# A change to a kernel

A Trainium2 kernel in Tile. Each change is traced through the code before it is run; then its result is given, and at the end why.

## The inputs

From the reference program:

~~~python
D_MODEL = 2048
BATCH = 1
SEQ = 256
DEPTH = 1
D_RET = 3 * D_MODEL // 8
D_MLSTM = 3 * D_MODEL // 8
D_S5 = D_MODEL // 4
D_MIX = D_RET + D_MLSTM + D_S5
RET_V_DIM = 128
RET_QK_DIM = 64
RET_HEADS = D_RET // RET_V_DIM
MLSTM_DIM = 128
MLSTM_HEADS = D_MLSTM // MLSTM_DIM
MLSTM_CONV = 4
S5_GROUP_CH = 16
S5_GROUPS = D_S5 // S5_GROUP_CH
S5_STATE = 64
D_FF = 5632
FFN_CONV = 3
CHUNK = 128
ROPE_BASE = 10000.0
EPS = 1e-6
D_IN = 2 * RET_HEADS * RET_QK_DIM + 2 * D_RET + 4 * D_MLSTM + 2 * MLSTM_HEADS + D_S5
kernel_name = "hybrid_retention_mlstm_s5_convffn"
_first_inputs = setup_inputs
_narrow_inputs = setup_inputs
~~~

The reference program's inputs, by name, type and shape:

~~~text
x: float32 [1, 256, 2048]
norm1_w: float32 [1, 2048]
w_in: float32 [1, 2048, 5900]
mlstm_conv_w: float32 [1, 4, 1536]
mlstm_conv_b: float32 [1, 1536]
mlstm_gate_b: float32 [1, 12]
ret_gn_w: float32 [1, 768]
mlstm_gn_w: float32 [1, 768]
s5_A_re: float32 [1, 32, 64]
s5_A_im: float32 [1, 32, 64]
s5_log_step: float32 [1, 32]
s5_B_re: float32 [1, 32, 64, 16]
s5_B_im: float32 [1, 32, 64, 16]
s5_C_re: float32 [1, 32, 16, 64]
s5_C_im: float32 [1, 32, 16, 64]
s5_D: float32 [1, 512]
s5_glu_w: float32 [1, 512, 512]
s5_glu_b: float32 [1, 512]
w_out: float32 [1, 2048, 2048]
norm2_w: float32 [1, 2048]
ffn_w_up: float32 [1, 2048, 11264]
ffn_conv_w: float32 [1, 3, 11264]
ffn_conv_b: float32 [1, 11264]
ffn_w_down: float32 [1, 5632, 2048]
final_norm_w: float32 [2048]
~~~

## The kernel

This version passes the check below. Parts that the changes do not touch are left out, as marked.

~~~python
import math
from contextlib import ExitStack
import numpy as np
import concourse.bass as bass
import concourse.tile as tile
from concourse import mybir
from concourse._compat import with_exitstack
F32 = mybir.dt.float32
F32R = mybir.dt.float32r
I32 = mybir.dt.int32
AF = mybir.ActivationFunctionType
ALU = mybir.AluOpType
T = 256
DM = 2048
KT = DM // 128
H6 = 6
DFF = 5632
NFF = DFF // 128
EPS = 1e-6
CH = 1024
_PP = {}
_n = 0
# ... lines 23 to 26 left out
NPP = _n
NP0 = _PP["n2"][0]
QK_ORDER = [0, 6, 1, 7, 2, 8, 3, 9, 4, 10, 5, 11]
@with_exitstack
def kernel_body(ctx: ExitStack, tc: tile.TileContext, a: dict, out: bass.AP):
    nc = tc.nc
    ADD, SUB, MUL, MAX = ALU.add, ALU.subtract, ALU.mult, ALU.max
    const = ctx.enter_context(tc.tile_pool(name="const", bufs=1))
    tiny = ctx.enter_context(tc.tile_pool(name="tiny", bufs=1))
    wraw = ctx.enter_context(tc.tile_pool(name="wraw", bufs=4))
    whi = ctx.enter_context(tc.tile_pool(name="whi", bufs=4))
    wlo = ctx.enter_context(tc.tile_pool(name="wlo", bufs=3))
    p2 = ctx.enter_context(tc.tile_pool(name="p2", bufs=47))
    p1 = ctx.enter_context(tc.tile_pool(name="p1", bufs=25))
    ps_a = ctx.enter_context(tc.tile_pool(name="ps_a", bufs=4, space=bass.MemoryType.PSUM))
    ps_m = ctx.enter_context(tc.tile_pool(name="ps_m", bufs=1, space=bass.MemoryType.PSUM))
    uid = [0]
    def name(p):
        uid[0] += 1
        return f"{p}_{uid[0]}"
    def s2(dt=F32):
        return p2.tile([128, 512], dt, tag="s2", name=name("s2"))
    def s1(dt=F32):
        return p1.tile([128, 256], dt, tag="s1", name=name("s1"))
    def acc_t():
        if not auto[0]:
            need("acc")
            room["acc"] -= 1
        return reuse("acc", ps_a.tile([128, 512], F32, tag="acc", name=name("acc")), 4)
    def mis_t():
        return reuse("mis", ps_m.tile([128, 512], F32, tag="mis", bufs=2, name=name("mis")), 2)
    def tn(shape, dt=F32):
        n = name("t")
        return tiny.tile(list(shape), dt, tag=n, name=n)
    def tp(shape, dt=F32):
        n = int(np.prod(shape[1:]))
        return tiny.tile(list(shape), dt, tag=f"tmp{n}", bufs=10, name=name("tp"))
# ... lines 64 to 67 left out
    def lat():
        return "dve", clk.dve + 0.1
    def after(t):
        return "dve", max(x[3] for x in wrote[t.tensor.name]) + 0.1
    def finish(gen):
        while True:
            try:
                next(gen)
            except StopIteration as e:
                return e.value
    def free(ap):
        return int(np.prod(ap.shape[1:]))
    HOP = {("dve", "dve"): 0.127, ("dve", "act"): 0.13, ("dve", "pe"): 0.26, ("act", "dve"): 0.13,
# ... lines 81 to 83 left out
    def span(ap):
        dims = list(ap.ap)
        lo = ap.offset % dims[0][0] if dims[0][0] else ap.offset
        return ap.tensor.name, lo, lo + sum((n - 1) * abs(st_) for st_, n in dims[1:]) + 1
# ... lines 88 to 104 left out
    def landed(ap, at):
        key, lo, hi = span(ap)
        wrote.setdefault(key, []).append((lo, hi, "dma", at))
    def last(key):
        return max([x[3] for tab in (wrote, was_read) for x in tab.get(key, ())], default=0.0)
    slots = {}
    def reuse(tag, ap, bufs):
        key = ap.tensor.name
        old = slots.setdefault(tag, [])
        if len(old) >= bufs:
            first = min(old, key=last)
            old.remove(first)
            was_read[key] = [(0, 1 << 30) + x[2:] for tab in (wrote, was_read) for x in tab.get(first, ())]
        old.append(key)
        return ap
# ... lines 120 to 141 left out
    FUNCS = {AF.Silu: "s", AF.Exp: "e", AF.Gelu_apprx_tanh: "g", AF.Tanh: "sg"}
    class Act:
        @staticmethod
        def copy(o, i):
            run("act", 0.09 + 0.00083 * free(o), [o], [i])
            return nc.scalar.copy(o, i)
        @staticmethod
        def activation(o, i, fn, **kw):
            have_fn = FUNCS.get(fn)
            if have_fn and clk.table not in have_fn:
                clk.table = have_fn[0]
                clk.act += 1.283
            run("act", 0.19 + 0.00083 * free(o), [o], [i] + list(kw.values()))
            return nc.scalar.activation(o, i, fn, **kw)
    class Pool:
        @staticmethod
        def __getattr__(fn):
            real = getattr(nc.gpsimd, fn)
            def go(o, *args, **kw):
                n = free(o)
                if fn == "tensor_tensor":
                    c = 0.3 + 0.1645 * n if kw["op"] == ALU.pow else 0.4 + 0.0021 * n
                else:
                    c = 0.4 + 0.00083 * n
                run("pool", c, [o], args + tuple(kw.values()))
                return real(o, *args, **kw)
            return go
        def scalar_tensor_tensor(self, o, x, s, y, op0, op1):
            z = tp(o.shape)
            if op0 == MUL:
                self.tensor_scalar(z, x, s, 0.0, op0=MUL, op1=ADD)
            else:
                self.tensor_scalar(z, x, 1.0, s, op0=MUL, op1=ADD)
            self.tensor_tensor(o, z, y, op=op1)
    V, S, G = Vec(), Act(), Pool()
    def mm(o, lhsT, rhs, start, stop, par=1):
        fast = lhsT.dtype == F32R
        c = max(free(o) / 2400.0, 0.107) * (1 if fast else 4 if free(o) > 64 else 2) / par
        run("pe", c, [o], [lhsT, rhs])
        nc.tensor.matmul(o, lhsT=lhsT, rhs=rhs, start=start, stop=stop)
    def tr(o, i, ident):
        run("pe", 0.11, [o], [i, ident])
        nc.tensor.transpose(o, i, ident)
    hi_tasks, lo_tasks = [], []
    room = {"mis": 2, "pair": 1, "half": 0, "acc": 4, "s4": 8}
    def take(key, n=1):
        return "obj", lambda: room[key] >= n
    def grab(key, n=1):
        yield take(key, n)
        room[key] -= n
        times = sorted(last(k) for k in slots.get(key, ()))
        if len(times) == {"mis": 2, "pair": 1}[key]:
            yield "pe", times[n - 1] + 0.2
    def need(key, n=1):
        while room[key] < n:
            clk.pe += 0.25
            pump()
    def add(gen, hi=False):
        (hi_tasks if hi else lo_tasks).append([gen, ("dve", 0.0)])
    def step(lst, t):
        try:
            t[1] = next(t[0])
        except StopIteration:
            lst.remove(t)
    def pump(slack=None, until=None):
        lim = clk.pe + (SLACK if slack is None else slack) if until is None else until
        at_most = 0.8 if slack is None else slack
        while True:
            soon = None
            for lst in (hi_tasks, lo_tasks):
                for t in lst:
# ... lines 213 to 217 left out
                    elif kind == "act":
                        ok = at <= clk.dve and clk.act < clk.pe + at_most
                    else:
                        ok = at <= clk.dve
                        if not ok:
                            soon = at if soon is None else min(soon, at)
                    if ok and (lst is hi_tasks or clk.dve < lim):
                        step(lst, t)
                        break
# ... lines 227 to 229 left out
            else:
                if soon is not None and soon <= lim:
                    clk.dve = soon
                    continue
                return
    def drain():
        while hi_tasks or lo_tasks:
            n = len(hi_tasks) + len(lo_tasks)
            was = [t[1] for t in hi_tasks + lo_tasks]
            pump(1e9)
            if was == [t[1] for t in hi_tasks + lo_tasks]:
                clk.pe += 0.5
    pp0 = const.tile([128, NP0], F32, name="pp0")
    pp1 = const.tile([128, NPP - NP0], F32, name="pp1")
    ident = const.tile([128, 128], F32, name="ident")
    onesm = const.tile([128, 128], F32, name="onesm")
    def P(key, i=None, j=None):
        lo, hi = _PP[key]
        pp = pp0
        if lo >= NP0:
            pp, lo, hi = pp1, lo - NP0, hi - NP0
        if i is None:
            return pp[:, lo:hi]
        return pp[:, lo + i:lo + (i + 1 if j is None else j)]
    items = []
    def add_stream(ap, n, step=CH):
        first = len(items)
        for c in range(0, n, step):
            items.append(([ap[:, c:min(c + step, n)]], min(step, n - c)))
        return first
    NS = 4
    items += [([a["wu"][:, 512 * i:512 * (i + 1)]], 512) for i in range(NS)]
    add_stream(a["wu"][:, NS * 512:], (KT - NS) * 512)
    NU = len(items)
# ... lines 264 to 270 left out
    LATE = 6
# ... lines 272 to 288 left out
    LD, LH, LL = 5, 3, 2
    SLACK = 0.35
    HP = 300
    auto = [False]
    later, loaded = [], set()
    def have(*tiles):
        return "obj", lambda: all(t.tensor.name in loaded for t in tiles)
    def loads_to(i):
        while nxt[0] <= min(i, len(items) - 1):
# ... lines 298 to 301 left out
            else:
                t = reuse("wr", wraw.tile([128, CH], F32, tag="wr", name=f"wr{j}"), 4)
            for i, z in enumerate(ap):
                nc.sync.dma_start(out=t[:, i * n // len(ap):(i + 1) * n // len(ap)], in_=z)
            if not auto[0]:
                free_at = max([x[3] for x in was_read.get(t.tensor.name, ())], default=0.0)
                clk.dma = max(clk.dma, free_at + 1.3) + n / 703.0
                landed(t, clk.dma + 0.91)
            if later:
                dst, src = later.pop(0)
                nc.sync.dma_start(out=dst, in_=src)
                clk.dma += free(dst) / 703.0
                landed(dst, clk.dma + 0.91)
# ... lines 315 to 317 left out
    def highs_to(i):
        while nxt[1] <= min(i, len(items) - 1):
            j = nxt[1]
            loads_to(j)
            n = items[j][1]
            h = reuse("wh", whi.tile([128, CH], F32R, tag="wh", name=f"wh{j}"), 4)
            S.copy(h[:, :n], raw[j][:, :n])
            high[j] = h
            nxt[1] += 1
    def lows_to(i):
        while nxt[2] <= min(i, len(items) - 1):
            j = nxt[2]
            highs_to(j)
            n = items[j][1]
            t, h = raw.pop(j), high.pop(j)
            l = reuse("wl", wlo.tile([128, CH], F32R, tag="wl", name=f"wl{j}"), 3)
            V.tensor_tensor(l[:, :n], t[:, :n], h[:, :n], op=SUB)
            split[j] = (h, l)
            ready[j] = clk.dve + 0.26
            nxt[2] += 1
    def chunk(i, back=0):
        if auto[0]:
            with tc.high_priority(offset=HP):
                loads_to(i + LD)
                highs_to(i + LH)
                lows_to(i + LL)
        else:
            loads_to(i + LD)
            highs_to(i + LH - back)
            lows_to(i + LL - back)
        return split.pop(i)
    neg_half = const.tile([128, 12], F32, name="neg_half")
    neg_one = const.tile([128, 16], F32, name="neg_one")
    def rsqrt_(q, shape):
        z = tn(shape)
        G.tensor_tensor(z, q, neg_half[:, :int(np.prod(shape[1:]))].rearrange(
            "p (a b) -> p a b", a=shape[1]) if len(shape) > 2 else neg_half[:, :shape[1]], op=ALU.pow)
        return z
    def exp_steps(E, r, x, shape, lo=-87.0, hi=88.0):
        c, n, f, p = [tn(shape) if E is V else tp(shape) for _ in range(4)]
        ni = tn(shape, I32) if E is V else tp(shape, I32)
        yield E.tensor_scalar(c, x, lo, hi, op0=MAX, op1=ALU.min)
        yield E.tensor_scalar(n, c, 1.4426950408889634, 12582912.0, op0=MUL, op1=ADD)
# ... lines 361 to 368 left out
    def exp_(x, shape):
        r = tn(shape)
        for _ in exp_steps(G, r, x, shape):
            pass
        return r
    sq_acc = {}
    def add_square(key, src):
        n = src.shape[-1]
        if key not in sq_acc:
            sq_acc[key] = s2() if n > T else s1()
            S.activation(sq_acc[key], src, AF.Square)
        else:
            sq = s2() if n > T else s1()
            S.activation(sq, src, AF.Square)
            V.tensor_tensor(sq_acc[key], sq_acc[key], sq, op=ADD)
    def norm_scale(key):
        q = tn([128, 2])
        sq = sq_acc[key]
        n = sq.shape[-1] // T
        yield "pe", clk.dve + 0.1
        yield from grab("mis")
        ps = mis_t()
        for t in range(2):
            for i in range(n):
                mm(ps[:, t:t + 1], lhsT=sq[:, i * T + t * 128:i * T + (t + 1) * 128], rhs=onesm[:, 0:1],
                   start=(i == 0), stop=(i == n - 1))
        yield "dve", clk.pe + 0.2
        V.tensor_scalar(q, ps[:, 0:2], 1.0 / DM, EPS, op0=MUL, op1=ADD)
        yield lat()
        r = rsqrt_(q, [128, 2])
        yield after(r)
        yield have(*([ident, rot] if key == 1 else []))
        dg = s1()
        for t in range(2):
            V.tensor_scalar(dg[:, t * 128:(t + 1) * 128], ident, r[:, t:t + 1], None, op0=MUL)
        yield "pe", clk.dve + 0.1
        mm(ps[:, T:], lhsT=onesm, rhs=dg, start=True, stop=True)
        yield "dve", clk.pe + 0.2
        bc = const.tile([128, T], F32, tag="rbc", name=f"rbc{key}")
        S.copy(bc, ps[:, T:])
        room["mis"] += 1
        return r, bc
    def split_scaled(dst, src, scale):
        S.activation(dst[:, :T], src, AF.Copy, scale=scale)
        V.scalar_tensor_tensor(dst[:, T:], src, scale, dst[:, :T], op0=MUL, op1=SUB)
    def fm_part(ps, hl, ks, k0, acts, nk, swap=False):
        h, l = hl
        ws = [(k, slice((k - k0) * 128, (k - k0 + 1) * 128)) for k in ks]
        def highs():
            for k, w in ws:
                mm(ps, lhsT=h[:, w], rhs=acts[k], start=(k == 0), stop=(swap and k == nk - 1))
        def lows():
            for k, w in ws:
                mm(ps[:, T:], lhsT=l[:, w], rhs=acts[k][:, :T], start=False, stop=(not swap and k == nk - 1))
        for part in (lows, highs) if swap else (highs, lows):
            part()
    def fm_tile(first, acts, nk=KT):
        ps = acc_t()
        per = CH // 128
        for c in range(0, nk, per):
            fm_part(ps, chunk(first + c // per), range(c, min(c + per, nk)), c, acts, nk, swap=bool(c // per % 2))
            if not auto[0]:
                pump()
        return ps
    def fm_sum(ps):
        b = s1()
        S.copy(b, ps[:, T:])
        t = s1()
        V.tensor_tensor(t, ps[:, :T], b, op=ADD)
        return t
    def fm_evac(ps, kind="acc"):
        yield "dve", clk.pe + 0.1
        b = s1()
        S.copy(b, ps[:, T:])
        yield "dve", clk.act + 0.1
        t = s1()
        V.tensor_tensor(t, ps[:, :T], b, op=ADD)
        room[kind] += 1
        yield lat()
        return t
    def tm_tile(i, evac):
        first, n = st_tm[i], tm_cols[i]
        ps = [acc_t(), acc_t()]
        for k in range(KT):
            if k % 2 == 0:
                h, l = chunk(first + k // 2)
            w = slice((k % 2) * n, (k % 2 + 1) * n)
            for t in range(2):
                xh = xs[k][:, t * 128:(t + 1) * 128]
                xl = xs[k][:, T + t * 128:T + (t + 1) * 128]
                mm(ps[t][:, :n], lhsT=xh, rhs=h[:, w], start=(k == 0), stop=False)
                mm(ps[t][:, :n], lhsT=xh, rhs=l[:, w], start=False, stop=False)
                mm(ps[t][:, :n], lhsT=xl, rhs=h[:, w], start=False, stop=(k == KT - 1))
            if k % 2 == 1:
                pump()
        def task():
            yield "dve", clk.pe + 0.1
            for t in range(2):
                evac(t, ps[t])
                room["acc"] += 1
        add(task(), hi=True)
        pump()
    mix = {}
    st = {}
    def keep_up():
        return "dve", clk.pool
    sh5 = [128, 16]
    def s5_exps():
        step_, arg, mag = [tn(sh5) for _ in range(3)]
        yield from exp_steps(V, step_, P("ls"), sh5)
        st["step"] = step_
        yield V.tensor_tensor(arg, P("are"), step_, op=MUL)
        yield from exp_steps(V, mag, arg, sh5)
        st["mag"] = mag
    def s5_den():
        ar, ai = P("are"), P("aim")
        den, t1 = [tn(sh5) for _ in range(2)]
        G.tensor_tensor(den, ar, ar, op=MUL)
        G.tensor_tensor(t1, ai, ai, op=MUL)
        G.tensor_tensor(den, den, t1, op=ADD)
        G.tensor_tensor(den, den, neg_one, op=ALU.pow)
        return den
    def s5_params(den):
        sh = sh5
        yield "obj", lambda: "step" in st
        th = tn(sh)
        G.tensor_tensor(th, P("aim"), st["step"], op=MUL)
        c2 = math.floor((2.0 * math.pi - 6.28125) * 2.0 ** 20) / 2.0 ** 20
        c3 = 2.0 * math.pi - 6.28125 - c2
        k, ph, z, s, v = [tn(sh) for _ in range(5)]
        G.tensor_scalar(k, th, 1.0 / (2.0 * math.pi), 12582912.0, op0=MUL, op1=ADD)
        G.tensor_scalar(k, k, 1.0, -12582912.0, op0=MUL, op1=ADD)
        for i, c in enumerate((6.28125, c2, c3)):
            G.scalar_tensor_tensor(ph, k, -c, ph if i else th, op0=MUL, op1=ADD)
        G.tensor_scalar(ph, ph, 0.125, None, op0=MUL)
        yield keep_up()
        G.tensor_tensor(z, ph, ph, op=MUL)
        G.tensor_scalar(s, z, -1 / 5040, None, op0=MUL)
        G.tensor_scalar(v, z, 1 / 40320, None, op0=MUL)
        for cs, cc in ((1 / 120, -1 / 720), (-1 / 6, 1 / 24), (None, -0.5)):
# ... lines 509 to 511 left out
            yield keep_up()
        vs = tn([128, 2, 16])
        G.scalar_tensor_tensor(vs[:, 1], s, 1.0, ph, op0=ADD, op1=MUL)
        G.tensor_scalar(vs[:, 0], v, 1.0, 1.0, op0=MUL, op1=ADD)
        yield keep_up()
        def square(vs):
            w, o = tp([128, 2, 16]), tn([128, 2, 16])
            G.tensor_tensor(w, vs, vs[:, 1:2].to_broadcast([128, 2, 16]), op=MUL)
            G.tensor_scalar(o[:, 0], w[:, 1], -2.0, 1.0, op0=MUL, op1=ADD)
            G.tensor_scalar(o[:, 1], w[:, 0], 2.0, None, op0=MUL)
            return o
# ... lines 523 to 528 left out
        ar, ai = P("are"), P("aim")
        xr_, xi_, t1, t2, fr, fi = [tn(sh) for _ in range(6)]
        G.tensor_tensor(xr_, mag, v, op=MUL)
        G.tensor_tensor(xi_, mag, s, op=MUL)
# ... lines 533 to 546 left out
        yield have(*braw)
        frb = fr[:, :, None].to_broadcast([128, 16, 32])
        fib = fi[:, :, None].to_broadcast([128, 16, 32])
        br, bi = [b.rearrange("p (j c) -> p j c", j=16) for b in braw]
        o, tmp = [s2(), s2()], [s2(), s2()]
        v3 = "p (j c) -> p j c"
        for i, (b0, b1) in enumerate(((br, bi), (bi, br))):
            V.tensor_tensor(o[i].rearrange(v3, j=16), b0, frb, op=MUL)
            V.tensor_tensor(tmp[i].rearrange(v3, j=16), b1, fib, op=MUL)
            yield "dve", 0
        for i, op in enumerate((SUB, ADD)):
            V.tensor_tensor(o[i], o[i], tmp[i], op=op)
        yield "dve", 0
        yield have(cr, ci, ident)
        ncr = s2()
        S.activation(ncr, cr, AF.Copy, scale=-1.0)
        S.activation(ci, ci, AF.Copy, scale=-1.0)
        yield "pe", clk.dve + 0.2
        bt = []
        for i in range(2):
            yield from grab("mis")
            ps = mis_t()
            for c in range(4):
                tr(ps[:, c * 128:(c + 1) * 128], o[i][:, c * 128:(c + 1) * 128], ident)
            b = s2()
            S.copy(b, ps)
# ... lines 573 to 582 left out
        def double(cv, sv, js, n, m):
            er, ei = turn[m]
            erb = er[:, js][:, :, None].to_broadcast([128, n, m])
            eib = ei[:, js][:, :, None].to_broadcast([128, n, m])
            tw = [s1()[:, 0:n * m].rearrange("p (j c) -> p j c", j=n) for _ in range(2)]
            pairs = ((cv, sv, SUB), (sv, cv, ADD))
            for (src, oth, op), w in zip(pairs, tw):
# ... lines 590 to 595 left out
        for m in (2, 4, 8, 16):
            yield from double(cv, sv, slice(0, 16), 16, m)
            yield lat()
        ct, sn = [], []
        for c in range(4):
            js = slice(4 * c, 4 * c + 4)
            for lst, src in ((ct, cv), (sn, sv)):
                d = s2()
# ... lines 604 to 606 left out
        for m in (32, 64):
            for c in range(4):
                yield from double(ct[c], sn[c], slice(4 * c, 4 * c + 4), 4, m)
        st.update(cr=cr, nci=ci, ncr=ncr, ct=ct, sn=sn, er=turn[128][0], ei=turn[128][1])
    u_sb, y_sb = {}, {}
    def s4():
        return p4.tile([128, 1024], F32, tag="s4", name=name("s4"))
    bu = {}
    def s5_inputs():
        yield "obj", lambda: "bt" in st
        for c in range(4):
# ... lines 618 to 620 left out
            while room["pair"] < 1 or room["mis"] < 2:
                yield "obj", lambda: room["pair"] >= 1 and room["mis"] >= 2
            yield from grab("pair")
            yield from grab("mis", 2)
            pj = reuse("pair", ps_m.tile([128, 1024], F32, tag="pair", name=name("pj")), 1)
            banks = [mis_t(), mis_t(), pj[:, :512], pj[:, 512:]]
            for i in range(2):
                for e in range(4):
                    r = slice(32 * e, 32 * e + 32)
                    mm(banks[e][:, i * T:(i + 1) * T], lhsT=st["bt"][i][r, c * 128:(c + 1) * 128], rhs=u[r, :],
                       start=True, stop=True, par=4)
            bu[c] = banks[:2], [pj], clk.pe + 0.2
    def s5_group(c):
# ... lines 634 to 636 left out
        for pr in range(2):
            j0 = 4 * c + 2 * pr
            yield "obj", lambda: c in bu and room["s4"] >= 4 and "busy" not in st
            st["busy"] = True
            room["s4"] -= 4
            yield "dve", bu[c][2]
            m1, m2 = s4(), s4()
            v4 = "p (e a t) -> p e a t"
            for m, tab in ((m1, ct), (m2, sn)):
                yield "dve", 0
                for i, b in enumerate(bu[c][pr]):
                    n = b.shape[-1]
                    e = n // 512
                    V.tensor_tensor(m[:, i * n:(i + 1) * n].rearrange(v4, e=e, a=4), b.rearrange(v4, e=e, a=4),
                                    tab[:, 2 * pr + i * e:2 * pr + (i + 1) * e, None, :].to_broadcast([128, e, 4, 128]),
                                    op=MUL)
            room["pair" if pr else "mis"] += 1 if pr else 2
# ... lines 654 to 659 left out
            V.tensor_tensor(zv[:, :, 1], mv[0][:, :, 1], mv[1][:, :, 0], op=SUB)
            mags = [st["mag"][:, j0 + e:j0 + e + 1].to_broadcast([128, 128]) for e in range(2)]
            for i in range(2):
                for e in range(2):
                    w = slice((2 * e + i) * 128, (2 * e + i + 1) * 128)
                    V.tensor_tensor_scan(z[:, w], mags[e], zi[:, w], 0.0, op0=MUL, op1=ADD)
                yield "dve", 0
            yield lat()
            end = z[:, 127:512:128].rearrange("p (e i) -> p e i", e=2)
            ta, tb = tp([128, 2, 2]), tp([128, 2, 2])
            V.tensor_tensor(ta, end, st["er"][:, j0:j0 + 2][:, :, None].to_broadcast([128, 2, 2]), op=MUL)
            V.tensor_tensor(tb, end, st["ei"][:, j0:j0 + 2][:, :, None].to_broadcast([128, 2, 2]), op=MUL)
            yield lat()
            V.tensor_tensor(ta[:, :, 0], ta[:, :, 0], tb[:, :, 1], op=SUB)
            V.tensor_tensor(ta[:, :, 1], ta[:, :, 1], tb[:, :, 0], op=ADD)
            yield lat()
            for i in range(2):
                for e in range(2):
                    w = slice(512 + (2 * e + i) * 128, 512 + (2 * e + i + 1) * 128)
                    V.tensor_tensor_scan(z[:, w], mags[e], zi[:, w], ta[:, e, i:i + 1], op0=MUL, op1=ADD)
                yield "dve", 0
# ... lines 681 to 683 left out
            for n, tab in ((n1, ct), (n2, sn)):
                no = n.rearrange("p (e i c t) -> p e i c t", e=2, i=2, c=2)
                for e in range(2):
                    V.tensor_tensor(no[:, e], zo[:, e],
                                    tab[:, 2 * pr + e][:, None, None, :].to_broadcast([128, 2, 2, 128]), op=MUL)
                yield "dve", 0
            prods += [(n1, n2, 0), (n1, n2, 512)]
# ... lines 691 to 695 left out
        terms = (("cr", 0, 0), ("ncr", 1, T), ("nci", 1, 0), ("nci", 0, T))
        for i, (w, which, half) in enumerate(terms):
            for e in range(4):
                j = 4 * c + e
                o = prods[e][2] + half
                mm(y[32 * e:32 * e + 32, :T], lhsT=st[w][:, j * 32:(j + 1) * 32], rhs=prods[e][which][:, o:o + T],
                   start=(i == 0), stop=(i == 3), par=4)
        room["s4"] += 4
        yield "dve", clk.pe + 0.2
        yv = s1()
        V.scalar_tensor_tensor(yv, u_sb[c], P("sd", c), y[:, :T], op0=MUL, op1=ADD)
        room["mis"] += 1
        y_sb[c] = yv
    def s5_gelu():
        gs, gl = [], []
        hgb = tn([128, 4])
        V.tensor_scalar(hgb, P("gb"), 0.5, None, op0=MUL)
        for c in range(4):
            yield "obj", lambda: len(y_sb) > max(c, 2)
            g = s1()
            S.activation(g, y_sb[c], AF.Gelu_apprx_tanh)
            d = s2(F32R)
# ... lines 718 to 723 left out
    def glu_evac(f, ps):
        z = yield from fm_evac(ps, "mis")
        t = s1()
        S.activation(t, z, AF.Tanh, bias=st["hgb"][:, f:f + 1], scale=0.5)
        yield "dve", clk.act + 0.1
        o = s1()
        V.scalar_tensor_tensor(o, t, 1.0, st["g"][f], op0=ADD, op1=MUL)
        d = s2(F32R)
        S.activation(d[:, :T], o, AF.Copy, scale=0.5)
        yield "dve", clk.act + 0.1
        V.scalar_tensor_tensor(d[:, T:], o, 0.5, d[:, :T], op0=MUL, op1=SUB)
        mix[12 + f] = d
    def head_norm(o_sb, gate, gw, base, extra=None):
        mv = tn([128, 2, 6, 2])
        bs = tn([128, 2, 6, 6])
        for t in range(2):
            for h in range(6):
# ... lines 741 to 751 left out
        G.tensor_scalar(q, mv[:, :, :, 1] if extra is None else q, 1.0, EPS, op0=MUL, op1=ADD)
        r = rsqrt_(q, sh)
        if extra is not None:
            G.tensor_tensor(r, r, extra, op=MUL)
        nb = tn(sh)
        G.scalar_tensor_tensor(nb, mv[:, :, :, 0], -1.0, r, op0=MUL, op1=MUL)
        yield after(nb)
        for half in range(2):
            for t in range(2):
                for h in range(3 * half, 3 * half + 3):
                    yield "act", clk.dve if h == 0 else 0
                    x = o_sb[t, half][:, (h % 3) * 128:(h % 3 + 1) * 128]
                    S.activation(x, x, AF.Identity, scale=r[:, t, h:h + 1], bias=nb[:, t, h:h + 1])
        for half in range(2):
            yield "obj", lambda: (1, half) in gate
# ... lines 767 to 774 left out
            for hh in range(3):
# ... lines 776 to 778 left out
                for t in range(2):
                    tr(ps[:, t * 128:(t + 1) * 128], o_sb[t, half][:, hh * 128:(hh + 1) * 128], ident)
                yield "dve", clk.pe + 0.2
                d = s2(F32R)
                S.activation(d[:, :T], ps[:, :T], AF.Copy, scale=gw[:, h:h + 1])
                yield "dve", clk.act + 0.1
                V.scalar_tensor_tensor(d[:, T:], ps[:, :T], gw[:, h:h + 1], d[:, :T], op0=MUL, op1=SUB)
# ... lines 786 to 788 left out
    def rotate(ps, i):
        q = yield from fm_evac(ps)
        yield "obj", lambda: "cosr" in st
        sw = s1()
        for b in range(4):
            o = b ^ 1
            S.copy(sw[32 * b:32 * b + 32, :], q[32 * o:32 * o + 32, :])
        t1 = s1()
        V.tensor_tensor(t1, q, st["cosr"], op=MUL)
        yield "dve", clk.act + 0.1
        V.tensor_tensor(sw, sw, st["sinr"], op=MUL)
        yield lat()
        V.tensor_tensor(t1, t1, sw, op=ADD)
        rqk[i] = t1
    rv, rg, mvx, mo = {}, {}, {}, {}
    def ret_heads():
        yield "obj", lambda: len(rqk) == 6 and (1, 1) in rv
        dec, o_sb, sd = [], {}, {}
        for h in range(6):
# ... lines 808 to 811 left out
        def scores(hp):
# ... lines 813 to 815 left out
            for lo, hi, kc, q0 in ((0, 256, 0, 0), (256, 384, 1, 128)):
                for e in range(2):
                    r = slice(64 * e, 64 * e + 64)
                    mm(pss[e][:, lo:hi], lhsT=rqk[3 + hp][r, kc * 128:(kc + 1) * 128], rhs=rqk[hp][r, q0:],
                       start=True, stop=True, par=2)
            yield "dve", clk.pe + 0.2
            for e in range(2):
# ... lines 823 to 828 left out
        for half in range(2):
# ... lines 830 to 834 left out
            for i in range(3):
                h = half * 3 + i
                w = slice(i * 128, (i + 1) * 128)
                mm(po[0][:, w], lhsT=sd[h][:, 0:128], rhs=rv[0, half][:, w], start=True, stop=True)
                mm(po[1][:, w], lhsT=sd[h][:, 128:256], rhs=rv[0, half][:, w], start=True, stop=False)
                mm(po[1][:, w], lhsT=sd[h][:, 256:384], rhs=rv[1, half][:, w], start=False, stop=True)
            yield "dve", clk.pe
            for t in range(2):
# ... lines 843 to 848 left out
    def gates():
# ... lines 850 to 852 left out
        f = gt[:, :, 6:12]
        lf, e = tn(sh), tn(sh)
        G.tensor_scalar(lf, f, 0.0, None, op0=ALU.min)
        G.scalar_tensor_tensor(e, lf, 2.0, f, op0=MUL, op1=SUB)
        e = exp_(e, sh)
        z, z2, p = [tn(sh) for _ in range(3)]
        G.tensor_scalar(z, e, 1.0, 2.0, op0=MUL, op1=ADD)
        yield after(z)
        V.reciprocal(z, z)
        G.tensor_tensor(z, z, e, op=MUL)
        G.tensor_tensor(z2, z, z, op=MUL)
# ... lines 864 to 866 left out
        G.scalar_tensor_tensor(p, p, 1.0, z, op0=ADD, op1=MUL)
# ... lines 868 to 872 left out
        for t in range(2):
            tr(ps[:6, t * 128:(t + 1) * 128], gt[:, t, 0:6], ident)
            tr(ps[:6, T + t * 128:T + (t + 1) * 128], lf[:, t, :], ident)
        g = s2()
        S.copy(g[:6, :], ps[:6, :])
        room["mis"] += 1
        yield "dve", clk.act + 0.1
        fc, am, mx, mxs = s1(), s1(), s1(), s1(F32R)
        nc.gpsimd.memset(mxs[0:38, :].bitcast(F32), 0.0)
        one = onesm[0:6, 0:1].to_broadcast([6, T])
        V.tensor_tensor_scan(fc[:6, :], one, g[:6, T:], 0.0, op0=MUL, op1=ADD)
        yield lat()
# ... lines 885 to 889 left out
        S.copy(mxs[0:6, :], mx[:6, :])
        sel = tn([38, 6], F32R)
        V.tensor_tensor(sel, ident[0:38, 0:6], ident[0:38, 32:38], op=ADD)
        yield "pe", clk.dve + 0.2
        yield from grab("mis")
        ps = mis_t()
        for t in range(2):
            tr(ps[:, t * 8:t * 8 + 6], am[:6, t * 128:(t + 1) * 128], ident[:6, :6])
            tr(ps[:, 16 + t * 8:16 + t * 8 + 6], fc[:6, t * 128:(t + 1) * 128], ident[:6, :6])
        yield "dve", clk.pe + 0.2
        V.tensor_tensor(mxs[32:38, :], mx[:6, :], mxs[0:6, :].bitcast(F32), op=SUB)
        asb = tn([128, 2, 6])
        V.tensor_copy(asb, ps[:, 0:16].rearrange("p (t h) -> p t h", t=2)[:, :, 0:6])
        nm = tn([128, 2, 6])
        V.tensor_scalar(nm, ps[:, 16:32].rearrange("p (t h) -> p t h", t=2)[:, :, 0:6], -1.0,
                        0.5 * math.log(128.0), op0=MUL, op1=ADD)
# ... lines 906 to 910 left out
    def conv_task(ps, taps, w, bias, rbc):
        t = yield from fm_evac(ps)
        V.tensor_tensor(t, t, rbc, op=MUL)
        yield "dve", clk.dve + 0.1
        y = s1()
        S.activation(y, t, AF.Identity, scale=w[:, taps - 1:taps], bias=bias)
        yield "dve", clk.act + 0.1
        for d in range(1, taps):
            V.scalar_tensor_tensor(y[:, d:], t[:, :T - d], w[:, taps - 1 - d:taps - d], y[:, d:], op0=MUL, op1=ADD)
            yield lat()
        return y
    def qk_task(ps, i):
        yield have(pp1)
        y = yield from conv_task(ps, 4, P("cw", 4 * i, 4 * i + 4), P("cb", i), st["rbc"])
        S.activation(y, y, AF.Silu)
        mq[i] = y
    def ml_heads():
        o_sb, wt = {}, {}
        den = tn([128, 2, 6])
        yield "obj", lambda: "mx" in st and 0 in mq and 6 in mq
        mask = s2()
        later.append((mask[:, :384], a["mask"]))
        yield have(mask)
        for half in range(2):
            for i in range(3):
                h = half * 3 + i
                yield "obj", lambda: "mx" in st and len(mq) == 12
                yield "pe", clk.dve
                yield from grab("mis", 2)
                pm, pq = mis_t(), mis_t()
                one = st["sel"][:, h:h + 1].to_broadcast([38, 128])
                mm(pm[:, 0:256], lhsT=one, rhs=st["mx"][:38, :], start=True, stop=True)
                mm(pm[:, 256:384], lhsT=one, rhs=st["mx"][:38, 128:], start=True, stop=True)
                mm(pq[:, 0:256], lhsT=mq[6 + h][:, 0:128], rhs=mq[h], start=True, stop=True)
                mm(pq[:, 256:384], lhsT=mq[6 + h][:, 128:256], rhs=mq[h][:, 128:], start=True, stop=True)
                yield "dve", clk.pe - 0.5
                w = s2()
# ... lines 948 to 958 left out
            for i in range(3):
                h = half * 3 + i
                w = slice(i * 130, i * 130 + 129)
                v0, v1 = mvx[0, half][:, w], mvx[1, half][:, w]
                mm(po[0][:, w], lhsT=wt[h][:, 0:128], rhs=v0, start=True, stop=True)
                mm(po[1][:, w], lhsT=wt[h][:, 128:256], rhs=v0, start=True, stop=False)
                mm(po[1][:, w], lhsT=wt[h][:, 256:384], rhs=v1, start=False, stop=True)
            yield "dve", clk.pe + 0.2
            for t in range(2):
# ... lines 968 to 973 left out
        yield "dve", clk.act + 0.1
        c = tn([128, 2, 6])
        V.scalar_tensor_tensor(c, den, -1.0, den, op0=MUL, op1=MAX)
        yield lat()
# ... lines 978 to 980 left out
        yield lat()
        hg = tn([128, 6])
        V.tensor_scalar(hg, P("mgn"), 0.5, None, op0=MUL)
        yield from head_norm(o_sb, mo, hg, 6, extra=c)
    phase1 = ExitStack()
    p4 = phase1.enter_context(tc.tile_pool(name="p4", bufs=8))
# ... lines 987 to 989 left out
    nc.gpsimd.memset(onesm, 1.0)
    nc.scalar.activation(tn([128, 1]), onesm[:, 0:1], AF.Square)
    nc.gpsimd.memset(neg_half, -0.5)
    nc.gpsimd.memset(neg_one, -1.0)
    clk.dma += 0.15
    warm = mis_t()
    for _ in range(9):
        mm(warm[:, :128], lhsT=onesm, rhs=onesm, start=True, stop=True)
    clk.pe = 4.8
    xr, xat = [None] * 8, {}
    def load_x(k, n):
        c = k // 2
        if xr[c] is None:
            xr[c] = s2()
        w = slice((k % 2) * T, (k % 2 + n) * T)
        nc.sync.dma_start(out=xr[c][:, w], in_=a["x"][c][:, w])
        clk.dma += 0.37 * n
        for i in range(n):
            xat[k + i] = clk.dma + 0.91
        landed(xr[c][:, w], clk.dma + 0.91)
# ... lines 1010 to 1022 left out
    def u_evac(f, ps):
        t = yield from fm_evac(ps, "acc" if f < 2 else "half")
        room["pair"] += f == 3
        yield "obj", lambda: "rbc" in st
        V.tensor_tensor(t, t, st["rbc"], op=MUL)
        u_sb[f] = t
    def first_norm():
        r, bc = yield from norm_scale(1)
        rh = tn([128, 2])
        V.tensor_scalar(rh, r, 0.5, None, op0=MUL)
        for i in range(2):
            V.tensor_tensor(rot[:, i * T:(i + 1) * T], rot[:, i * T:(i + 1) * T], bc, op=MUL)
        st.update(r=r, rh=rh, rbc=bc, cosr=rot[:, :T], sinr=rot[:, T:])
    xs, ups = [], [acc_t(), acc_t()]
    room["pair"] -= 1
    pair = reuse("pair", ps_m.tile([128, 1024], F32, tag="pair", name=name("u")), 1)
# ... lines 1039 to 1041 left out
    def square():
        c = len(sqs)
        sq = s2()
        S.activation(sq, xr[c], AF.Square)
        if c > 0:
            V.tensor_tensor(sqs[0], sqs[0], sq, op=ADD)
        sqs.append(sq)
    exps = s5_exps()
    def fill(n):
        for _ in range(n):
            next(exps, None)
    for j, ks in enumerate(kts):
        fill(3 if j < 2 else 6)
        pump(until=max(last(raw[j].tensor.name), xat[ks[-1]]))
        if j > 1:
            highs_to(j)
        for k in ks:
            d = s2(F32R)
            S.activation(d[:, :T], xr[k // 2][:, (k % 2) * T:(k % 2 + 1) * T], AF.Copy, scale=P("n1", k))
            xs.append(d)
        if j > 1:
# ... lines 1063 to 1069 left out
        if j + 4 == NU:
            rot = s2()
            raws = [s2() for _ in range(4)]
            later += [(ident, a["ident"]), (rot, a["rot"])]
            later += [(raws[i], a["s5b" if i < 2 else "s5c"][i % 2]) for i in range(4)]
            later += [(pp1, a["pp"][:, NP0:])]
            st["raws"] = raws
        if j >= NU - 6 and len(sqs) < 8:
            square()
        hl = split.pop(j)
        for i, k in enumerate(ks):
            o = [slice(i * 512 + f * 128, i * 512 + (f + 1) * 128) for f in range(4)]
            for f in range(4):
                mm(ups[f], lhsT=hl[0][:, o[f]], rhs=xs[k], start=(k == 0), stop=False)
            for f in range(4):
                mm(ups[f][:, T:], lhsT=hl[1][:, o[f]], rhs=xs[k][:, :T], start=False, stop=(k == KT - 1))
    def squares():
        while len(sqs) < 8:
            square()
            yield "dve", clk.act + 0.1
        sq_acc[1] = sqs[0]
        yield from first_norm()
    for f in range(4):
        add(u_evac(f, ups[f]), hi=True)
    add(squares(), hi=True)
    for i in range(6):
        add(rotate(fm_tile(st_fm[4 + i], xs), i), hi=True)
    while "r" not in st:
        clk.pe += 0.25
        pump()
    r1, r1h = st["r"], st["rh"]
    def gated(fn, dst, half, sc):
        def f(t, ps):
            d = s2()
            S.activation(d[:, :384], ps[:, :384], fn, scale=sc[:, t:t + 1])
            dst[t, half] = d
        return f
    def rv0_evac(t, ps):
        if t == 0:
            st["gt"] = tn([128, 2, 12])
        V.scalar_tensor_tensor(st["gt"][:, t, :], ps[:, 0:12], r1[:, t:t + 1], P("gate"), op0=MUL, op1=ADD)
        rv[t, 0] = s2()
        S.activation(rv[t, 0][:, :384], ps[:, 12:396], AF.Copy, scale=r1[:, t:t + 1])
        st[f"gt{t}"] = True
    def mv_evac(half):
        def f(t, ps):
            d = s2()
            v3 = d[:, 0:390].rearrange("p (h d) -> p h d", h=3)
            nc.gpsimd.memset(v3[:, :, 128:130], 1.0)
            S.activation(v3[:, :, 0:128], ps[:, :384].rearrange("p (h d) -> p h d", h=3), AF.Copy,
                         scale=r1[:, t:t + 1])
            mvx[t, half] = d
        return f
    tm_tile(0, rv0_evac)
    tm_tile(1, gated(AF.Copy, rv, 1, r1))
    for n, i in enumerate(QK_ORDER):
        add(qk_task(fm_tile(st_fm[10 + n], xs), i), hi=True)
    tm_tile(2, mv_evac(0))
    tm_tile(3, mv_evac(1))
# ... lines 1129 to 1133 left out
    def out_evac(f, ps, kind="acc"):
# ... lines 1135 to 1138 left out
        d = s2(F32R)
        S.activation(d[:, :T], t, AF.Copy, scale=P("n2", f))
        sq = s1()
        S.activation(sq, t, AF.Square)
        yield "dve", clk.act + 0.1
        V.scalar_tensor_tensor(d[:, T:], t, P("n2", f), d[:, :T], op0=MUL, op1=SUB)
        if 2 in sq_acc:
            V.tensor_tensor(sq_acc[2], sq_acc[2], sq, op=ADD)
        else:
            sq_acc[2] = sq
        xs2[f] = d
    def get_x(f):
        if f % 2 == 0:
            xres[f // 2] = s2()
            nc.sync.dma_start(out=xres[f // 2], in_=a["x"][f // 2])
            clk.dma = max(clk.dma, clk.pe) + 0.73
            landed(xres[f // 2], clk.dma + 0.91)
    def glu():
# ... lines 1157 to 1160 left out
        for f in range(4):
            need("mis")
            room["mis"] -= 1
            ps = mis_t()
            ws = [slice((k % 2) * 512 + f * 128, (k % 2) * 512 + (f + 1) * 128) for k in range(4)]
            for k in range(4):
                mm(ps, lhsT=hls[k // 2][0][:, ws[k]], rhs=st["gs"][k], start=(k == 0), stop=False)
            for k in range(4):
                mm(ps[:, T:], lhsT=hls[k // 2][1][:, ws[k]], rhs=st["gs"][k][:, :T], start=False, stop=(k == 3))
            add(glu_evac(f, ps), hi=True)
            pump()
    wps = [acc_t() for f in range(4)]
    for part in parts:
# ... lines 1174 to 1182 left out
        if fs[0] == len(wps) == 4:
            need("pair")
            room["pair"] -= 1
            pair = reuse("pair", ps_m.tile([128, 1024], F32, tag="pair", name=name("wo")), 1)
            wps += [pair[:, :512], pair[:, 512:]]
        hl = chunk(wo_first[part])
        for i, f in enumerate(fs):
            fm_part(wps[f], [z[:, i * CH // 2:] for z in hl], range(k0, k1), k0, mix, KT)
        for f in fs:
            if k1 == KT:
                add(out_evac(f, wps[f], "acc" if f < 4 else "half"), hi=True)
        pump()
    get_x(LATE)
    for f in range(LATE, 16):
        if f + 2 < 16:
            get_x(f + 2)
        add(out_evac(f, fm_tile(st_out[f], mix)), hi=True)
        pump()
    drain()
    xs2 = [xs2[f] for f in range(16)]
    manual.close()
    phase1.close()
    auto[0] = True
    pg = ctx.enter_context(tc.tile_pool(name="pg", bufs=14))
    def conv_silu(ps, taps, w, bias, rbc):
        t = fm_sum(ps)
        V.tensor_tensor(t, t, rbc, op=MUL)
        y = s1()
        S.activation(y, t, AF.Identity, scale=w[:, taps - 1:taps], bias=bias)
        for d in range(1, taps):
            V.scalar_tensor_tensor(y[:, d:], t[:, :T - d], w[:, taps - 1 - d:taps - d], y[:, d:], op0=MUL, op1=ADD)
        return y
    gact = []
    for i in range(NFF):
        pv = fm_tile(st_up[2 * i], xs2)
        pgt = fm_tile(st_up[2 * i + 1], xs2)
        if i == 0:
            rbc2 = finish(norm_scale(2))[1]
        j, k = 2 * i, 2 * i + 1
        val = conv_silu(pv, 3, P("fw", 3 * j, 3 * j + 3), P("fb", j), rbc2)
        gate = conv_silu(pgt, 3, P("fw", 3 * k, 3 * k + 3), P("fb", k), rbc2)
        S.activation(gate, gate, AF.Silu)
        V.tensor_tensor(val, val, gate, op=MUL)
        d = pg.tile([128, 512], F32R, tag="g", name=f"g{i}") if i < 14 else s2(F32R)
        S.copy(d[:, :T], val)
        V.tensor_tensor(d[:, T:], val, d[:, :T], op=SUB)
        gact.append(d)
    xf = []
    for f in range(14):
        t = fm_sum(fm_tile(st_dn[f], gact, NFF))
        V.tensor_tensor(t, t, x1[f], op=ADD)
        add_square(3, t)
        if f % 2 == 0:
            xf.append(s2())
        S.activation(xf[-1][:, (f % 2) * T:(f % 2 + 1) * T], t, AF.Copy, scale=P("nf", f))
        if f == 0:
            nft = s1()
            nc.sync.dma_start(out=nft, in_=a["nft"])
            px, xt = mis_t(), s2()
            for h in range(2):
                for i in range(2):
                    tr(px[:, (2 * h + i) * 128:(2 * h + i + 1) * 128], x1[14 + i][:, h * 128:(h + 1) * 128], ident)
            S.copy(xt, px)
    pl, pb = [acc_t(), acc_t()], mis_t()
    pre = tn([128, 2])
    hls = {}
    def last_part(h, c):
        if c not in hls:
            hls[c] = chunk(st_last + c)
        wh, wl = hls[c]
        for k in range(4 * c, 4 * c + 4):
            w = slice((k % 4) * T, (k % 4 + 1) * T)
            xh, xl = [gact[k][:, o + h * 128:o + (h + 1) * 128] for o in (0, T)]
            for m, (x, z) in enumerate(((xh, wh), (xh, wl), (xl, wh))):
                mm(pl[h][:, :T], lhsT=x, rhs=z[:, w], start=(k == m == 0), stop=(k == NFF - 1 and m == 2))
    def last_norm(h):
        t, sq, ss, q = s1(), s1(), tn([128, 1]), tn([128, 1])
        V.tensor_tensor(t, pl[h][:, :T], xt[:, h * T:(h + 1) * T], op=ADD)
        S.activation(sq, t, AF.Square, accum_out=ss)
        V.tensor_scalar(q, ss, 1.0 / DM, pre[:, h:h + 1], op0=MUL, op1=ADD)
        r = rsqrt_(q, [128, 1])
        yield
        bc = pb[:, h * 128:(h + 1) * 128]
        mm(bc, lhsT=r.to_broadcast([128, 128]), rhs=ident, start=True, stop=True)
        for g in (3, 0, 1, 2):
            if g == 1:
                yield
            o = s2()
            if g == 3:
                V.scalar_tensor_tensor(o[:, T:], t, r, nft, op0=MUL, op1=MUL)
                if h == 0:
                    nc.sync.dma_start(out=out[h, g][:, T:], in_=o[:, T:])
            for c in range(2 * g, min(2 * g + 2, 7)):
                w = slice((c % 2) * T, (c % 2 + 1) * T)
                x = xf[c].rearrange("p (k t) -> p k t", k=2)[:, :, h * 128:(h + 1) * 128]
                V.tensor_tensor(o[:, w].rearrange("p (k t) -> p k t", k=2), x,
                                bc[:, None, :].to_broadcast([128, 2, 128]), op=MUL)
            w = slice(0, T if g == 3 and h == 0 else 2 * T)
            nc.sync.dma_start(out=out[h, g][:, w], in_=o[:, w])
    for c in range(8):
        last_part(0, c)
        last_part(1, c)
        if c == 2:
            pq = mis_t()
            for h in range(2):
                mm(pq[:, h:h + 1], lhsT=sq_acc[3][:, h * 128:(h + 1) * 128], rhs=onesm[:, 0:1], start=True, stop=True)
            V.tensor_scalar(pre, pq[:, 0:2], 1.0 / DM, EPS, op0=MUL, op1=ADD)
    for c in range(8, 11):
        last_part(0, c)
    first, second = last_norm(0), last_norm(1)
    next(first)
    last_part(1, 8)
    last_part(1, 9)
    next(first)
    last_part(1, 10)
    next(second)
    finish(first)
    finish(second)
def constants():
    p = np.arange(128)
    t = np.arange(T, dtype=np.float32)
    inv = np.power(np.float32(10000.0), -(np.arange(0, 64, 2, dtype=np.float32) / np.float32(64)))
    ang = (t[:, None] * inv[None, :].astype(np.float32)).astype(np.float32).astype(np.float64)
    cos, sin = np.cos(ang).T, np.sin(ang).T
    sign = np.where(p % 64 < 32, -1.0, 1.0)[:, None]
    cosp, sinp = cos[p % 32], sin[p % 32] * sign
    d = np.arange(T)[None, :] - p[:, None]
    mask = np.where(d >= 0, 0.0, -1e30)
    f = lambda *p: np.concatenate(p, axis=1).astype(np.float32)
    lg = np.log1p(-np.exp2(-5.0 - np.arange(6)))
    dec = np.where(d >= 0, np.exp(np.maximum(d, 0)[None] * lg[:, None, None]), 0.0) * 64 ** -0.5
    dec = np.concatenate([dec, dec[:, :, :128]], axis=2).astype(np.float32)
    return {"ident": f(np.eye(128)), "rot": f(cosp, sinp), "mask": f(mask, mask[:, :128]), "decay": dec}
def layout(inputs):
    g = {k: np.asarray(v) for k, v in inputs.items()}
    c = np.ascontiguousarray
    def fm(w):
        k, m = w.shape
        return c(w.reshape(k // 128, 128, m // 128, 128).transpose(2, 1, 0, 3)).reshape(m // 128, 128, k)
    def tmaj(w):
        k, m = w.shape
        return c(w.reshape(k // 128, 128, m).transpose(1, 0, 2)).reshape(128, -1)
    def col(v):
        return v.reshape(-1, 128).T
# ... lines 1327 to 1329 left out
    a["x"] = c(g["x"][0].T.reshape(8, 2, 128, T).transpose(0, 2, 1, 3)).reshape(8, 128, 2 * T)
    qk = qk.reshape(DM, 12, 128)[:, QK_ORDER].reshape(DM, 1536)
    a["wu"] = tmaj(u)
    a["wfm"] = fm(np.concatenate([rq, rk, qk], axis=1))
# ... lines 1334 to 1339 left out
    pair = lambda z: np.stack([z[..., :DFF].reshape(z.shape[:-1] + (NFF, 128)),
                               z[..., DFF:].reshape(z.shape[:-1] + (NFF, 128))], axis=-2).reshape(z.shape)
# ... lines 1342 to 1345 left out
    a["nft"] = np.tile(nf[1792:], (128, 1))
# ... lines 1347 to 1350 left out
    parts = {"n1": col(g["norm1_w"][0]), "n2": col(g["norm2_w"][0]), "nf": col(nf),
# ... lines 1352 to 1354 left out
             "aim": st(g["s5_A_im"][0]), "ls": st(ls), "gate": np.tile(g["mlstm_gate_b"][0], (128, 1))}
    a["pp"] = np.concatenate([parts[n] for n in _PP], axis=1)
    def blocks(b):
        z = np.zeros((2, 64, 16, 2, 16), np.float32)
        for i in range(2):
            z[i, :, :, i, :] = b.reshape(16, 2, 64, 16)[:, i].transpose(1, 0, 2)
        return z.reshape(128, 512)
# ... lines 1362 to 1365 left out
def unpack(got):
    y = np.empty((1, T, DM), got.dtype)
    for h in range(2):
        rows = y[0, h * 128:(h + 1) * 128]
        rows[:, :1792] = got[h].reshape(4, 128, 4, 128).transpose(3, 0, 2, 1).reshape(128, DM)[:, :1792]
        rows[:, 1792:] = got[h, 3][:, T:]
    return y
def kernel(**inputs):
# ... lines 1374 to 1377 left out
    for name, arr in layout(inputs).items():
        arrays[f"in_{name}_dram"] = arr
        aps[name] = nc.dram_tensor(f"in_{name}_dram", arr.shape, mybir.dt.from_np(arr.dtype),
                                   kind="ExternalInput").ap()
    out = nc.dram_tensor("out_0_dram", (2, 4, 128, 2 * T), F32, kind="ExternalOutput").ap()
# ... lines 1383 to 1387 left out
~~~

## The check

Each version is built for the chip and then run in the instruction-level simulator with its race detector on. The run must end, and the outputs must be finite and agree with the reference within bounds. A version can fail by a data race, a semaphore race, a deadlock, NaN or inf, wrong values, a read of memory that it has not written, or a refusal by the build. The simulator fills memory that was never written with NaN and refuses most reads of bytes that still belong to an earlier tile. Tile gives a tile its slot at its first write; tiles of one tag take their slots in the order in which the code first writes them, while other ready work may be reordered; a deadlock over slots is found when the kernel is built. The race detector takes semaphore waits and drains, with what follows from them, as order. Queue order serves between TensorE's matmuls and transposes, except in the row-tile case below; on another engine it does not order a compute instruction's write after an earlier compute instruction's read, whatever the distance. It also counts as data races, when nothing orders them, two engines on one PSUM bank and 32-partition quadrant, reads included; two matmuls from different row tiles of one tiling mode into one bank and quadrant; and two Pool instructions in which different Q7 cores both read or both write the same 16 partitions, the cores being counted from each operand's start partition. A wait on an engine's compute instruction covers its earlier compute instructions. Most reads of SBUF or PSUM bytes last written under another tensor's name are refused, padding included.

## Change 1, to the kernel above

~~~diff
--- before.py
+++ after.py
@@ -1256,28 +1256,28 @@
             for m, (x, z) in enumerate(((xh, wh), (xh, wl), (xl, wh))):
                 mm(pl[h][:, :T], lhsT=x, rhs=z[:, w], start=(k == m == 0), stop=(k == NFF - 1 and m == 2))
     def last_norm(h):
-        t, sq, ss, q = s1(), s1(), tn([128, 1]), tn([128, 1])
+        t, sq, ss = s1(), s1(), tn([128, 1])
         V.tensor_tensor(t, pl[h][:, :T], xt[:, h * T:(h + 1) * T], op=ADD)
-        S.activation(sq, t, AF.Square, accum_out=ss)
-        V.tensor_scalar(q, ss, 1.0 / DM, pre[:, h:h + 1], op0=MUL, op1=ADD)
-        r = rsqrt_(q, [128, 1])
+        S.activation(sq, t, AF.Square, scale=DM ** -0.5, accum_out=ss)
+        V.tensor_tensor(t, t, nft, op=MUL)
+        r = tn([128, 1])
+        G.tensor_scalar(r, ss, pre[:, h:h + 1], -0.5, op0=ADD, op1=ALU.pow)
         yield
         bc = pb[:, h * 128:(h + 1) * 128]
-        mm(bc, lhsT=r.to_broadcast([128, 128]), rhs=ident, start=True, stop=True)
-        for g in (3, 0, 1, 2):
-            if g == 1:
+        tr(bc, r.to_broadcast([128, 128]), ident)
+        o3 = s2()
+        S.activation(o3[:, T:], t, AF.Copy, scale=r)
+        nc.sync.dma_start(out=out[h, 3][:, T:], in_=o3[:, T:])
+        for n, g in enumerate((0, 1, 2, 3)):
+            if n == 2:
                 yield
-            o = s2()
-            if g == 3:
-                V.scalar_tensor_tensor(o[:, T:], t, r, nft, op0=MUL, op1=MUL)
-                if h == 0:
-                    nc.sync.dma_start(out=out[h, g][:, T:], in_=o[:, T:])
+            o = o3 if g == 3 else s2()
             for c in range(2 * g, min(2 * g + 2, 7)):
                 w = slice((c % 2) * T, (c % 2 + 1) * T)
                 x = xf[c].rearrange("p (k t) -> p k t", k=2)[:, :, h * 128:(h + 1) * 128]
                 V.tensor_tensor(o[:, w].rearrange("p (k t) -> p k t", k=2), x,
                                 bc[:, None, :].to_broadcast([128, 2, 128]), op=MUL)
-            w = slice(0, T if g == 3 and h == 0 else 2 * T)
+            w = slice(0, T if g == 3 else 2 * T)
             nc.sync.dma_start(out=out[h, g][:, w], in_=o[:, w])
     for c in range(8):
         last_part(0, c)
~~~

### Trace

1. The diff, in order.
   - `t, sq, ss = s1(), s1(), tn([128, 1])`: the tile `q` goes. Pools p1 (tag s1) and tiny are touched.
   - `S.activation(sq, t, AF.Square, scale=DM ** -0.5, accum_out=ss)`: an immediate scale is added.
   - `V.tensor_tensor(t, t, nft, op=MUL)`: a new in-place write of `t`, [128, 256].
   - `r = tn([128, 1])` with `G.tensor_scalar(r, ss, pre[:, h:h + 1], -0.5, op0=ADD, op1=ALU.pow)`: replaces the Vector scale-and-add and `rsqrt_`.
   - `tr(bc, r.to_broadcast([128, 128]), ident)`: replaces the matmul into `pb`, columns h*128 to h*128+128.
   - `o3 = s2()`, a ScalarE Copy with `scale=r`, and a DMA of `out[h, 3][:, T:]`, now for both h.
   - Group order is 0, 1, 2, 3, with the yield at n == 2; `o` is `o3` for g == 3.
   - The final slice is `0..T` for g == 3 at both h.

2. Does the arithmetic of the statistic stay the same? Before: q = ss/DM + pre, with ss = sum of t². Now the scale acts before the function, so Square(t·DM^-0.5) = t²/DM and ss is already the mean's share. `pre` holds sum/DM + EPS from `V.tensor_scalar(pre, pq[:, 0:2], 1.0 / DM, EPS, op0=MUL, op1=ADD)`. Then r = (ss + pre)^-0.5. The value agrees to rounding.

3. Is the Pool instruction legal? `ss`, `pre` and `r` come from `tn`, SBUF in the tiny pool, so no PSUM operand reaches GpSimd. The scalars are a [128,1] fp32 pointer and an immediate -0.5. The wrapper calls `real(o, *args, **kw)` with o=r, args=(ss, pre[:, h], -0.5), and kw op0, op1. Its cost line reads `kw["op"]` only for `fn == "tensor_tensor"`; for `tensor_scalar` it takes the other branch, so no KeyError. `run` receives floats and enums in other calls too, such as `G.tensor_scalar(z, e, 1.0, 2.0, op0=MUL, op1=ADD)`. A pointer scalar in Pool's tensor_scalar is possible in the class itself: `self.tensor_scalar(z, x, s, 0.0, ...)` may carry one, and `scalar_tensor_tensor(nb, ..., -1.0, r...)` passes an immediate there. Pow on Pool exists as `tensor_tensor` with `op=ALU.pow`. Pow as op1 of `tensor_scalar` on Pool is not printed; the operand kinds are ordinary, and the Trainium skill does not say which ALU ops Pool's tensor_scalar takes. This remains a residual risk.

4. `pre` is written when? The c == 2 pass of the loop `for c in range(8)` traces the Vector write, and `last_norm` bodies start at `next(first)` after c = 10. Each column h is written by `tensor_scalar(pre, ...)`. The reader moved from Vector to Pool; Tile tracks that dependency and adds the semaphore. Partitions 0 to 127 are aligned on every operand, so each Q7 core reads its own 16.

5. Does the in-place multiply disturb Square? Square reads `t` on ScalarE, then Vector writes `t`. That is a cross-engine write after read, which Tile tracks through the tile's history. The preceding Vector add writes `t`, then the multiply reads it: Tile tracks that too. Square is traced before the multiply, so it sees unmultiplied `t`. `nft` is written by its DMA at f == 0 under its own name, in tag `s1`. Does it still own its slot? p1 has 25 slots; the old code read `nft` in the same function, only slightly later. A reader extends lifetime, and both h reads exist before any release. Shape [128,256] matches `a["nft"]`, tiled to 128 rows by 256 columns.

6. Is the transpose right? `tr(bc, i, ident)` computes in.T @ identity. in[p, j] = r[p], so out[j, n] = r[n], a row-broadcast as wanted. The former matmul with lhsT=r broadcast and rhs=ident gave out[m, n] = sum over p of r[p]·ident[p, n] = r[n]. The results match. Dtypes: r is F32, ident F32, `pb` F32, so output equals the input dtype, which transposes require. A stride-0 stationary operand already stood as `lhsT=r.to_broadcast([128, 128])`. The wrapper's `run` reads [i, ident] the same way. If `is_transpose` makes the data the moving operand, a stride-0 moving pattern is still plain element steps; `st["sel"]...to_broadcast` shows the stationary kind only. `span` computes with abs of the step, so 0 is fine.

7. PSUM bits: `pb` is one mis tile, [128,512] F32, one bank. h = 0 writes columns 0–127, h = 1 columns 128–255. Each is a single complete write, nothing accumulates, so clearing the bank's bits harms no group. The other mis tile use, `pq = mis_t()`, and `px`: three tiles px, pb, pq on bufs=2. First writes come in order px (f == 0), pq (c == 2), pb (first `tr`). Is pb's slot order altered? `pl, pb = ..., mis_t()` is only the tile() call; the first write of pb comes after pq as before, and px's last reader, `S.copy(xt, px)`, is done. No change.

8. PSUM collisions: the second `tr` writes bank pb while Vector reads of h = 0 are pending. Trace: next(first) runs to the first yield; part(1,8), part(1,9); next(first) issues tr, o3, groups 0 and 1, then yields; part(1,10); next(second) does h = 1's statistics; finish(first) issues groups 2 and 3; finish(second) issues tr for h = 1. All of h = 0's Vector reads of `bc` are traced before it. Tile serializes same-bank pairs of two engines within a tensor, so tr waits on those. ScalarE's `o3` reads SBUF only.

9. The generator count: yields per generator are two, as before. first: next, next, finish. second: next, then finish runs through the remaining yield. `finish` loops until StopIteration. n == 2 means g == 2, reached once.

10. Output coverage: for h = 0 and 1, out[h,3] columns T: from `o3[:, T:]`, columns 0:T from the last DMA. For g == 3, c runs over range(6, 7): c = 6, w = 0..T. It is written before the DMA of 0..T. Groups 0 to 2 write both halves for c = 0..5 and DMA 512 columns. No unwritten byte is stored, and the two DMAs touch disjoint columns of DRAM.

11. Value of the last part: o3 = Copy(t·nft·r), against the former (t·r)·nft. Equal but for rounding. `AF.Copy` with a pointer scale appears elsewhere: `S.activation(rv[t, 0][:, :384], ps[:, 12:396], AF.Copy, scale=r1[:, t:t + 1])`. `FUNCS` does not list Copy, so the wrapper takes the plain path.

12. Slots for p2: `o3` is allocated and written at once, then held across groups 0–2. Per h there are four s2 tiles, as before (one for each g). The first-write order is o3, 0, 1, 2, matching the earlier 3, 0, 1, 2. For h = 0, o3's last access now comes at finish(first), after part(1,10), which writes no s2 tile; `last_norm(1)` before its yield takes only s1 and tn. p2 has 47 slots. Live ones are gact's i ≥ 14 (30), xf (7), xt (1), which is 38, plus up to four for h = 0 and four for h = 1: 46. Even with all eight live it fits; earlier tiles such as xs2 are released after their last reads, so no wait cycle forms.

13. The tiny pool loses q and `rsqrt_`'s z and gains r: one [128,1] tile less per h.

14. Weighing. The riskiest new accesses are the Pool `tensor_scalar` with pow as second op and the transpose of a broadcast operand. The first has only SBUF fp32 operands and an ordinary form; the second is closed by F32 on all three operands and out[j, n] = r[n]. The in-place multiply of `t` is ordered after Square by tracked dependencies. No fault was followed to a failure, so the forecast is a pass, with some doubt over builder acceptance of the Pool operation.

Verdict before the run: it passes the check (chance of passing: 83 in 100).

### Result

The version was refused by the build.

~~~text
AssertionError: tensor_scalar on nc.gpsimd: op0=add and op1=pow must each be one of bypass, add, subtract, mult, max, min, is_equal, is_gt, is_ge, is_le, is_lt, the Pool engine's TENSOR_SCALAR op set (neuron-cc: NCC_IXCG966 "Instruction engine check failed (Pool)"; a bit-vector op pair is a Vector-engine-only form there, NCC_IBIR766). not_equal and the bit-vector ops run on nc.vector.tensor_scalar; divide, pow, mod and abs_max on neither engine's tensor_scalar
  line 1384, in kernel: kernel_body(tc, aps, out)
  line 1293, in kernel_body: next(first)
  line 1264, in last_norm: G.tensor_scalar(r, ss, pre[:, h:h + 1], -0.5, op0=ADD, op1=ALU.pow)
  line 167, in go: return real(o, *args, **kw)
~~~

## Trying a fix

The message refuses `op0=add` and `op1=pow` on `nc.gpsimd`: pow is outside the Pool TENSOR_SCALAR set, and neither engine's tensor_scalar takes it. The call is the change's `G.tensor_scalar(r, ss, pre[:, h:h + 1], -0.5, op0=ADD, op1=ALU.pow)`, line 1264. It is reached by `next(first)`, line 1293, and passed on by the wrapper's `return real(o, *args, **kw)`, line 167. Step 3 left this operation open as a risk. The add alone is allowed, so pow is the fault. A repair can form (ss + pre)^-0.5 with an accepted form of pow. `rsqrt_` does that with a Pool `tensor_tensor` against `neg_half`, in the passing kernel. The add can be a Pool `tensor_tensor` too, which keeps the Vector engine out of this step as the change intended. No other printed `tensor_scalar` names pow.

~~~diff
--- before.py
+++ after.py
@@ -1261,6 +1261,7 @@
         S.activation(sq, t, AF.Square, scale=DM ** -0.5, accum_out=ss)
         V.tensor_tensor(t, t, nft, op=MUL)
-        r = tn([128, 1])
-        G.tensor_scalar(r, ss, pre[:, h:h + 1], -0.5, op0=ADD, op1=ALU.pow)
+        q = tn([128, 1])
+        G.tensor_tensor(q, ss, pre[:, h:h + 1], op=ADD)
+        r = rsqrt_(q, [128, 1])
         yield
         bc = pb[:, h * 128:(h + 1) * 128]
~~~

Both Pool instructions are now `tensor_tensor` forms that `s5_den` already uses, add and pow. All operands are fp32 [128, 1] in SBUF from partition 0, so each core reads its own writes. The tiny pool again holds `ss`, `q` and `z` per half, as in the passing kernel. What remains is that the build stopped before the transpose of the broadcast `r` and the longer hold of `o3`; both look sound. Chance of passing: 87 in 100.

The patched version passed the check.

The run confirms that the refusal is gone and that nothing behind it fails the check; the patched version was not run on a chip. The patch cures the fault for the check: pow no longer reaches a `tensor_scalar`. It gives up the fold of the add and the power into one Pool instruction: they are two instructions again, but both now run on Pool, so this step of the statistic stays off Vector. No other printed place needs mending.

## Why change 1 failed

The rule that decides the case is the builder's, given in its message: each ALU op of a Pool `tensor_scalar` has to be in that instruction's own set, whatever another instruction on the same engine accepts. Before the change these lines were safe because `rsqrt_` raised to the power by `tensor_tensor` against `neg_half`, and the scale-and-add was a Vector `tensor_scalar` with `MUL` and `ADD` alone.

On a chip. The build refuses this version, so no program exists and nothing reaches a chip.

The trace in hindsight. Step 3 went wrong. It asked whether the Pool instruction is legal, tested memory spaces, dtypes and the wrapper's cost line, then noted that "Pow as op1 of `tensor_scalar` on Pool is not printed" and carried it on as "a residual risk". Its support, that "Pow on Pool exists as `tensor_tensor`", says nothing of `tensor_scalar`. The printed code hinted the other way: every printed pow is a `tensor_tensor` against a memset constant, `neg_half` in `rsqrt_` and `neg_one` in `s5_den`, and the wrapper's cost line prices pow only under `fn == "tensor_tensor"`. Step 14 then called the form "ordinary".

The steps on the transpose (6) and on the slots (12) bear on the patched version, which keeps those lines and passed. Step 12 counts 38 s2 tiles and eight output tiles, 46 in all, under the pool's 47.

To carry over. When a change moves an ALU op into another instruction or onto another engine, check the op against the set of that instruction on that engine. Here pow in a Pool `tensor_tensor` does not carry over to `tensor_scalar`, and by the message the Vector engine's `tensor_scalar` does not take it either. A constant tile kept only to serve as an exponent is a hint that the immediate form may not be available.
